# A change to a kernel

A Trainium2 kernel in Tile for eight cores. Each change is traced through the code before it is run; then its result is given, and at the end why.

## The inputs

From the reference program:

~~~python
D_MODEL = 1024
BATCH = 1
SEQ = 256
DEPTH = 2
N_Q_HEADS = 8
N_KV_HEADS = 2
HEAD_DIM = 128
Q_GROUP = N_Q_HEADS // N_KV_HEADS
ATTN_WIDTH = N_Q_HEADS * HEAD_DIM
KV_WIDTH = N_KV_HEADS * HEAD_DIM
ROPE_AXIS_DIM = HEAD_DIM // 2
ROPE_THETA = 10000.0
GRID_W = 64
Q_BLOCK = 128
LRU_WIDTH = D_MODEL
LRU_BLOCKS = 8
LRU_BLOCK_W = LRU_WIDTH // LRU_BLOCKS
CONV_WIDTH = 4
CONV_PAD_LEFT = 2
CONV_PAD_RIGHT = 1
LRU_C = 8.0
N_BRANCHES = 2
IN_WIDTH = ATTN_WIDTH + 2 * KV_WIDTH + 2 * LRU_WIDTH + N_BRANCHES * D_MODEL
D_FF = 2816
N_EXPERTS = 8
TOP_K = 2
EXPERT_FF = 3584
N_DENSE = (DEPTH + 1) // 2
N_MOE = DEPTH // 2
N_MOD = 6
NORM_EPS = 1e-6
kernel_name = "hybrid_rglru_gqa_axialrope_moe_encoder"
~~~

The reference program's inputs, by name, type and shape, before any split over the cores:

~~~text
x: bfloat16 [1, 256, 1024]
c: bfloat16 [1, 1024]
w_mod: bfloat16 [2, 1024, 6144]
b_mod: bfloat16 [2, 6144]
w_in: bfloat16 [2, 1024, 5632]
q_norm_gain: bfloat16 [2, 128]
k_norm_gain: bfloat16 [2, 128]
conv_w: bfloat16 [2, 4, 1024]
conv_b: bfloat16 [2, 1024]
lru_w_a: bfloat16 [2, 2, 8, 128, 128]
lru_b_a: bfloat16 [2, 2, 1024]
lru_w_x: bfloat16 [2, 2, 8, 128, 128]
lru_b_x: bfloat16 [2, 2, 1024]
lru_lambda: bfloat16 [2, 2, 1024]
w_o_attn: bfloat16 [2, 1024, 1024]
w_o_lru: bfloat16 [2, 1024, 1024]
w_out: bfloat16 [2, 1024, 1024]
ffn_w_gate: bfloat16 [1, 1024, 2816]
ffn_w_up: bfloat16 [1, 1024, 2816]
ffn_w_down: bfloat16 [1, 2816, 1024]
router_w: bfloat16 [1, 1024, 8]
router_b: bfloat16 [1, 8]
moe_w_gate: bfloat16 [1, 8, 1024, 3584]
moe_w_up: bfloat16 [1, 8, 1024, 3584]
moe_w_down: bfloat16 [1, 8, 3584, 1024]
final_gain: bfloat16 [1024]
~~~

## The kernel

This version passes the check below. Parts that the changes do not touch are left out, as marked.

~~~python
import math
import numpy as np
import ml_dtypes
import concourse.tile as tile
import concourse.bass as bass
from concourse import mybir
ALL = ("core_a", "core_b", "hbm")
BF = mybir.dt.bfloat16
F32 = mybir.dt.float32
ACT = mybir.ActivationFunctionType
OP = mybir.AluOpType
GROUPS = [list(range(8))]
EPS = 1e-6
P = 128
S = 256
def input_shard_spec():
    return {
        "w_mod": (None, None, ALL),
        "conv_w": (None, None, ALL),
        "conv_b": (None, ALL),
        "lru_w_a": (None, None, ALL, None, None),
        "lru_w_x": (None, None, ALL, None, None),
        "lru_b_a": (None, None, ALL),
        "lru_b_x": (None, None, ALL),
        "lru_lambda": (None, None, ALL),
        "w_o_attn": (None, None, ALL),
        "w_o_lru": (None, None, ALL),
        "w_out": (None, None, ALL),
# ... lines 29 to 37 stand in the diff
    inv = np.exp(-math.log(10000.0) * (2.0 * f / 64)).astype(np.float32)
    t = np.arange(256)
    ang = np.stack([(t // 64)[:, None] * inv, (t % 64)[:, None] * inv], axis=1)
    cos = np.stack([np.cos(ang)] * 2, axis=2).reshape(256, 128)
    sin = np.stack([-np.sin(ang), np.sin(ang)], axis=2).reshape(256, 128)
    cos = cos.reshape(2, 128, 128).transpose(1, 0, 2).reshape(128, 256)
    sin = sin.reshape(2, 128, 128).transpose(1, 0, 2).reshape(128, 256)
    ident = np.eye(128)
    ones = np.ones((128, 128))
    sel = np.zeros((128, 2, 32))
# ... lines 48 to 56 stand in the diff
    out = outs[0]
    V, A, G, T, SY = nc.vector, nc.scalar, nc.gpsimd, nc.tensor, nc.sync
    cb_np, cf_np = _consts()
    cbd = nc.inline_tensor(cb_np, name="cb_const")
    cfd = nc.inline_tensor(cf_np, name="cf_const")
    pid = nc.partition_id()
    from contextlib import ExitStack
# ... lines 64 to 98 stand in the diff
        rows2 = pb.tile([P, P], BF, name="rows2")
        xtok = pb.tile([P, 2, 1024], BF, name="hT", tag="hT", bufs=1)
        A.dma_start(out=cb[:], in_=cbd[:, :])
        A.dma_start(out=rows[0:8, :], in_=ins["c"].rearrange("o (k p) -> (o k) p", p=P))
        A.dma_start(out=rows[8:104, :], in_=ins["b_mod"].rearrange("l (k p) -> (l k) p", p=P))
        wmod = []
        for l in range(2):
            wm = pb.tile([P, 8, 768], BF, name=f"wmod{l}")
            wmod.append(wm)
        SY.dma_start(out=wmod[0][:, 0:4, :], in_=ins["w_mod"][0, 0:512].rearrange("(k p) f -> p k f", p=P))
        SY.dma_start(out=wmod[0][:, 4:8, :], in_=ins["w_mod"][0, 512:1024].rearrange("(k p) f -> p k f", p=P))
        A.dma_start(out=xtok[:], in_=ins["x"][0].rearrange("(t p) f -> p t f", p=P))
        A.dma_start(out=cf[:], in_=cfd[:, :])
        A.dma_start(out=rows2[0:8, :], in_=ins["conv_w"].rearrange("l j f -> (l j) f"))
        A.dma_start(out=rows2[8:10, :], in_=ins["conv_b"][:, :])
        A.dma_start(out=rows2[10:14, :], in_=ins["lru_b_a"].rearrange("l d f -> (l d) f"))
        A.dma_start(out=rows2[14:18, :], in_=ins["lru_b_x"].rearrange("l d f -> (l d) f"))
        A.dma_start(out=rows2[18:22, :], in_=ins["lru_lambda"].rearrange("l d f -> (l d) f"))
        grow = pb.tile([P, 2, 2, 128], BF, name="grow")
        A.dma_start(out=grow[:, 0], in_=ins["q_norm_gain"].rearrange("(o l) d -> o l d", o=1).broadcast_to([P, 2, 128]))
        A.dma_start(out=grow[:, 1], in_=ins["k_norm_gain"].rearrange("(o l) d -> o l d", o=1).broadcast_to([P, 2, 128]))
        def load_win(l):
            w = pb.tile([P, 8, 7, 128], BF, name="win", tag="win", bufs=1)
            kv = pid // 4
            for i, off in enumerate([pid * 128 + 1536, pid * 128, kv * 128 + 1024, kv * 128 + 1280,
                                     pid * 128 + 2560, pid * 128 + 3584, pid * 128 + 4608]):
                SY.dma_start(out=w[:, :, i, :], in_=ins["w_in"][l, :, bass.ds(off, 128)].rearrange("(k p) f -> p k f", p=P))
            return w
        def load_lru(l):
            w = pb.tile([P, 4, 128], BF, name="lruw", tag="lruw", bufs=2)
            SY.dma_start(out=w[:, 0:2, :], in_=ins["lru_w_a"][l, :, 0].rearrange("d i j -> i d j"))
            SY.dma_start(out=w[:, 2:4, :], in_=ins["lru_w_x"][l, :, 0].rearrange("d i j -> i d j"))
            return w
        def load_wo(l):
            w = pb.tile([P, 3, 8, 128], BF, name="wo", tag="wo", bufs=1)
            for i, n in enumerate(["w_o_attn", "w_o_lru", "w_out"]):
                SY.dma_start(out=w[:, i], in_=ins[n][l].rearrange("(k p) f -> p k f", p=P))
# ... lines 136 to 139 left out
        SY.dma_start(out=wmod[1][:, 0:4, :], in_=ins["w_mod"][1, 0:512].rearrange("(k p) f -> p k f", p=P))
        SY.dma_start(out=wmod[1][:, 4:8, :], in_=ins["w_mod"][1, 512:1024].rearrange("(k p) f -> p k f", p=P))
# ... lines 142 to 144 left out
        SY.dma_start(out=wfg[:], in_=ins["ffn_w_gate"][0].rearrange("(k p) f -> p k f", p=P))
        SY.dma_start(out=wfu[:], in_=ins["ffn_w_up"][0].rearrange("(k p) f -> p k f", p=P))
        SY.dma_start(out=wfd[:, 0:2, :], in_=ins["ffn_w_down"][0, 0:256].rearrange("(k p) f -> p k f", p=P))
        SY.dma_start(out=wfd[0:96, 2, :], in_=ins["ffn_w_down"][0, 256:352])
        pr = ps([P, 104], BF)
        T.transpose(pr[:], rows[0:104, :], ident[0:104, 0:104])
        vecs = pb.tile([P, 104], F32, name="vecs")
        V.tensor_copy(out=vecs[:], in_=pr[:])
        pr2 = ps([P, 22], BF)
        T.transpose(pr2[:], rows2[0:22, :], ident[0:22, 0:22])
        vec2 = pb.tile([P, 22], F32, name="vec2")
        V.tensor_copy(out=vec2[:], in_=pr2[:])
        cth = pb.tile([P, 8], F32, name="cth")
        A.activation(out=cth[:], in_=vecs[:, 0:8], func=ACT.Tanh, scale=0.5)
        cact2 = pb.tile([P, 8], F32, name="cact2")
        V.scalar_tensor_tensor(out=cact2[:], in0=cth[:], scalar=1.0, in1=vecs[:, 0:8], op0=OP.add, op1=OP.mult)
        cact = pb.tile([P, 8], BF, name="cact")
        V.tensor_scalar(out=cact[:], in0=cact2[:], scalar1=0.5, scalar2=None, op0=OP.mult)
        lam = vec2[:, 18:22]
        sp_a = pb.tile([P, 4], F32, name="sp_a")
        V.scalar_tensor_tensor(out=sp_a[:], in0=lam, scalar=-1.0, in1=lam, op0=OP.mult, op1=OP.min)
        sp_e = pb.tile([P, 4], F32, name="sp_e")
        A.activation(out=sp_e[:], in_=sp_a[:], func=ACT.Exp)
        sp_l = pb.tile([P, 4], F32, name="sp_l")
        A.activation(out=sp_l[:], in_=sp_e[:], func=ACT.Ln, bias=1.0)
        sp_m = pb.tile([P, 4], F32, name="sp_m")
        V.tensor_scalar(out=sp_m[:], in0=lam, scalar1=-1.0, scalar2=0.0, op0=OP.mult, op1=OP.max)
# ... lines 172 to 174 left out
        V.tensor_tensor(out=c4f, in0=sp_m[:], in1=sp_l[:], op=OP.add)
        V.tensor_scalar(out=c4f, in0=c4f, scalar1=4.0, scalar2=None, op0=OP.mult)
        V.tensor_scalar(out=c4n[:].rearrange("p l d -> p (l d)"), in0=c4f, scalar1=-1.0, scalar2=None, op0=OP.mult)
        c2 = pb.tile([P, 2, 2], F32, name="c2")
        c2b = pb.tile([P, 2, 2], F32, name="c2b")
        V.tensor_scalar(out=c2[:].rearrange("p l d -> p (l d)"), in0=c4f, scalar1=0.5, scalar2=None, op0=OP.mult)
        V.tensor_scalar(out=c2b[:].rearrange("p l d -> p (l d)"), in0=c4f, scalar1=0.5 * (1 + 1e-6), scalar2=None, op0=OP.mult)
        hb = pb.tile([P, 8], F32, name="hb")
        V.tensor_scalar(out=hb[:], in0=vec2[:, 10:18], scalar1=0.5, scalar2=None, op0=OP.mult)
        gcos = pb.tile([P, 2, 2, 2, 128], F32, name="gcos")
        gsin = pb.tile([P, 2, 2, 2, 128], F32, name="gsin")
        for l in range(2):
            for t in range(2):
                for i in range(2):
                    gr = grow[:, i, l, :]
                    G.tensor_tensor(out=gcos[:, l, t, i], in0=cosR[:, t * 128:(t + 1) * 128], in1=gr, op=OP.mult)
                    G.tensor_tensor(out=gsin[:, l, t, i].rearrange("p (a h f) -> p a h f", a=2, h=2),
# ... lines 192 to 194 left out
        for l in range(2):
            for j in range(4):
                G.tensor_scalar(out=diag[:, l, j], in0=ident, scalar1=vec2[:, 4 * l + j:4 * l + j + 1], scalar2=None, op0=OP.mult)
        def all_gather(dst, src, pattern="R p f -> S p R f"):
            with tc.collective(replica_groups=GROUPS, shared_outs=[dst], sems=1) as cc:
                (recv,) = cc.sems
                inc = cc.remote_dma_broadcast_einops(dst, src, remote_sem=recv, repeat=pattern)
                cc.wait_inc(recv, inc, acquire=[dst])
        def all_to_all(dst, src, pattern):
            with tc.collective(replica_groups=GROUPS, shared_outs=[dst], sems=1) as cc:
                (recv,) = cc.sems
                inc = cc.remote_dma_broadcast_einops(dst, src, remote_sem=recv, rearrange=pattern)
                cc.wait_inc(recv, inc, acquire=[dst])
        sc32, shT, gown = [], [], []
        def do_mod(l):
            pm = ps([P, 6])
            for j in range(6):
                for k in range(8):
                    T.matmul(pm[:, j:j + 1], wmod[l][:, k, j * 128:(j + 1) * 128], cact[:, k:k + 1], start=(k == 0), stop=(k == 7))
            mine = pb.tile([P, 6], F32, name=f"modmine{l}")
            V.tensor_copy(out=mine[:], in_=pm[:])
            raw = pb.tile([P, 8, 6], F32, name=f"modraw{l}")
            all_gather(raw[:], mine[:])
            m = modT[l]
            mf = m[:].rearrange("p a b -> p (a b)")
            V.tensor_tensor(out=mf, in0=raw[:].rearrange("p a b -> p (a b)"), in1=vecs[:, 8 + 48 * l:8 + 48 * (l + 1)], op=OP.add)
            s32 = pa.tile([P, 2, 8], F32, name=f"sc32_{l}")
            for i, ty in enumerate((1, 4)):
                V.tensor_scalar(out=s32[:, i, :], in0=mf[:, ty * 8:ty * 8 + 8], scalar1=1.0, scalar2=32.0, op0=OP.add, op1=OP.mult)
            sc32.append(s32)
            shT.append([mf[:, 0:8], mf[:, 24:32]])
            go = pa.tile([P, 6], F32, name=f"gown{l}")
            V.tensor_copy(out=go[:], in_=mf.rearrange("p (t k) -> p t k", k=8)[:, :, bass.ds(pid, 1)].rearrange("p t o -> p (t o)"))
            g1h = pa.tile([P, 1], F32, name=f"g1h{l}")
            V.tensor_scalar(out=g1h[:], in0=go[:, 2:3], scalar1=0.5, scalar2=None, op0=OP.mult)
            gown.append((g1h, go[:, 5:6]))
        do_mod(0)
        xT = pb.tile([P, 8, S], BF, name="xT", tag="xT", bufs=2)
        for k in range(8):
            pt = ps([P, S], BF)
            for t in range(2):
                T.transpose(pt[:, t * 128:(t + 1) * 128], xtok[:, t, k * 128:(k + 1) * 128], ident)
            if k % 2 == 0:
                V.tensor_copy(out=xT[:, k, :], in_=pt[:])
            else:
# ... lines 240 to 245 stand in the diff
            pcol = ps([P, 2])
            sq = pool.tile([P, 8, S], BF, name="sq", tag="mh", bufs=1)
            for k in range(8):
                if k % 2 == 0:
                    A.activation(out=sq[:, k], in_=x[:, k, :], func=ACT.Square)
                else:
                    V.tensor_tensor(out=sq[:, k], in0=x[:, k, :], in1=x[:, k, :], op=OP.mult)
            for t in range(2):
                for k in range(8):
                    T.matmul(pcol[:, t:t + 1], sq[:, k, t * 128:(t + 1) * 128], ones[:, 0:1], start=(k == 0), stop=(k == 7))
            rc = pool.tile([P, 2], F32, name="rc", tag="rc", bufs=2)
            V.tensor_scalar(out=rc[:], in0=pcol[:], scalar1=1024 * EPS, scalar2=None, op0=OP.add)
            rcol = pool.tile([P, 2], F32, name="rcol", tag="rcol", bufs=2)
            G.tensor_tensor(out=rcol[:], in0=rc[:], in1=mhalf, op=OP.pow)
            dg_ = pool.tile([P, 2, 128], F32, name="rdg", tag="rdg", bufs=1)
            for t in range(2):
                V.tensor_scalar(out=dg_[:, t], in0=identf, scalar1=rcol[:, t:t + 1], scalar2=None, op0=OP.mult)
            prow = ps([P, S])
            T.matmul(prow[:], onesf[:], dg_[:].rearrange("p t f -> p (t f)"), start=True, stop=True)
            rsb = pool.tile([P, S], F32, name="rsb", tag="rsb", bufs=2)
            V.tensor_copy(out=rsb[:], in_=prow[:])
            for k in range(8):
                t1 = pool.tile([P, S], F32, name="nt", tag="nt", bufs=2)
                V.scalar_tensor_tensor(out=t1[:], in0=x[:, k, :], scalar=sc32[l][:, which, k:k + 1], in1=rsb[:], op0=OP.mult, op1=OP.mult)
                A.activation(out=h[:, k, :], in_=t1[:], func=ACT.Identity, bias=shT[l][which][:, k:k + 1])
            return h, rsb
        share = {"h0": "T0", "h1": "T1", "g2": "t1_q", "g3": "t2_q",
                 "xg": "nt2", "m0": "gt0", "m1": "gt1"}
        def tmp(shape, dt, name, bufs=1):
            name = share.get(name, name)
            return pb.tile(shape, dt, name=name, tag=name, bufs=bufs)
        def mixer(l, x, win, wo):
            h, _ = norm_mod(pb, x, l, 0)
            def proj(i):
                p_ = ps([P, S])
                for k in range(8):
                    T.matmul(p_[:], win[:, k, i, :], h[:, k, :], start=(k == 0), stop=(k == 7))
                return p_
            pxr = proj(0)
            xrp = tmp([P, 260], BF, "xrp")
            G.memset(xrp[:, 0:2], 0.0)
            G.memset(xrp[:, 258:260], 0.0)
            V.tensor_copy(out=xrp[:, 2:258], in_=pxr[:])
            pc = ps([P, S])
            for j in range(4):
                T.matmul(pc[:], diag[:, l, j], xrp[:, j:j + 256], start=(j == 0), stop=(j == 3))
            xc = tmp([P, S], BF, "xc")
            V.tensor_scalar(out=xc[:], in0=pc[:], scalar1=vec2[:, 8 + l:9 + l], scalar2=None, op0=OP.add)
            vt = tmp([P, 2, 128], BF, "vt")
            qkr = tmp([P, 2, 2, 128], BF, "qkr")
            for t in range(2):
                pq = ps([P, 3, 128])
                for k in range(8):
                    T.matmul(pq[:].rearrange("p a f -> p (a f)"), h[:, k, t * 128:(t + 1) * 128],
                             win[:, k, 1:4, :].rearrange("p a f -> p (a f)"), start=(k == 0), stop=(k == 7))
                A.activation(out=vt[:, t], in_=pq[:, 2], func=ACT.Copy)
                s2 = tmp([P, 2], F32, "s2", 2)
                jk = tmp([P, 128], BF, "jk", 2)
                for i in range(2):
                    A.activation(out=jk[:], in_=pq[:, i], func=ACT.Square, accum_out=s2[:, i:i + 1])
                V.tensor_scalar(out=s2[:], in0=s2[:], scalar1=1.0 / 128, scalar2=EPS, op0=OP.mult, op1=OP.add)
                r2 = tmp([P, 2], F32, "r2", 2)
                G.tensor_tensor(out=r2[:], in0=s2[:], in1=mhalf, op=OP.pow)
                qn = tmp([P, 2, 128], F32, "qn", 2)
                for i in range(2):
                    V.tensor_scalar(out=qn[:, i], in0=pq[:, i], scalar1=r2[:, i:i + 1], scalar2=None, op0=OP.mult)
                t1 = tmp([P, 2, 128], F32, "t1_q")
                V.tensor_tensor(out=t1[:], in0=qn[:], in1=gcos[:, l, t], op=OP.mult)
                t2 = tmp([P, 2, 128], F32, "t2_q")
# ... lines 315 to 336 left out
            pt = tmp([P, 2, S], BF, "pT")
            ptp = [ps([P, S], BF) for _ in range(2)]
            for t in range(2):
# ... lines 340 to 343 left out
                nb = tmp([P, 1], F32, "nb", 2)
# ... lines 345 to 349 left out
                V.reciprocal(out=rs_[:], in_=sm[:])
                pn = tmp([P, S], BF, "pn", 2)
                V.tensor_scalar(out=pn[:], in0=pe[:], scalar1=rs_[:], scalar2=None, op0=OP.mult)
                for c in range(2):
                    T.transpose(ptp[c][:, t * 128:(t + 1) * 128], pn[:, c * 128:(c + 1) * 128], ident)
            for c in range(2):
                V.tensor_copy(out=pt[:, c], in_=ptp[c][:])
            po = ps([P, S])
            for c in range(2):
                T.matmul(po[:], vt[:, c], pt[:, c], start=(c == 0), stop=(c == 1))
            ot = tmp([P, S], BF, "ot")
            A.activation(out=ot[:], in_=po[:], func=ACT.Copy)
            ag_o = pb.tile([P, 8, S], BF, name="ag_o", tag="ag_o", bufs=1)
            all_gather(ag_o[:], ot[:])
            hs = []
            for d in range(2):
                a_ = tmp([P, S], F32, f"a{d}")
                A.activation(out=a_[:], in_=thr[d][:], func=ACT.Exp, scale=c4n[:, l, d:d + 1], bias=c4n[:, l, d:d + 1])
                Tt = tmp([P, S], F32, f"T{d}")
                A.activation(out=Tt[:], in_=thr[d][:], func=ACT.Tanh, scale=c2[:, l, d:d + 1], bias=c2b[:, l, d:d + 1])
                sT = tmp([P, S], F32, f"thr{d}")
                A.activation(out=sT[:], in_=Tt[:], func=ACT.Sqrt)
                v_ = thi[d]
                V.scalar_tensor_tensor(out=v_[:], in0=thi[d][:], scalar=1.0, in1=xc[:], op0=OP.add, op1=OP.mult)
                V.scalar_tensor_tensor(out=sT[:], in0=a_[:], scalar=1.0, in1=sT[:], op0=OP.add, op1=OP.mult)
                u_ = tmp([P, S], F32, f"u{d}")
                V.tensor_tensor(out=u_[:], in0=sT[:], in1=v_[:], op=OP.mult)
                h_ = tmp([P, S], F32, f"h{d}")
                if d == 0:
                    V.tensor_tensor_scan(out=h_[:], data0=a_[:], data1=u_[:], initial=0.0, op0=OP.mult, op1=OP.add)
                else:
                    V.tensor_tensor_scan(out=h_[:, ::-1], data0=a_[:, ::-1], data1=u_[:, ::-1], initial=0.0, op0=OP.mult, op1=OP.add)
                hs.append(h_)
            pg = proj(4)
            xg = tmp([P, S], F32, "xg")
            A.activation(out=xg[:], in_=pg[:], func=ACT.Copy)
            g2 = tmp([P, S], F32, "g2")
            A.activation(out=g2[:], in_=pg[:], func=ACT.Square, scale=math.sqrt(0.044715))
            g3 = tmp([P, S], F32, "g3")
            V.scalar_tensor_tensor(out=g3[:], in0=g2[:], scalar=1.0, in1=xg[:], op0=OP.add, op1=OP.mult)
            gth = tmp([P, S], F32, "gth")
            A.activation(out=gth[:], in_=g3[:], func=ACT.Tanh, scale=math.sqrt(2.0 / math.pi))
            gl = tmp([P, S], F32, "gl")
            V.scalar_tensor_tensor(out=gl[:], in0=gth[:], scalar=1.0, in1=xg[:], op0=OP.add, op1=OP.mult)
            hsum = tmp([P, S], F32, "hsum")
            G.tensor_tensor(out=hsum[:], in0=hs[0][:], in1=hs[1][:], op=OP.add)
            yl = tmp([P, S], BF, "yl")
            V.scalar_tensor_tensor(out=yl[:], in0=hsum[:], scalar=0.25, in1=gl[:], op0=OP.mult, op1=OP.mult)
            ag_l = pb.tile([P, 8, S], BF, name="ag_l", tag="ag_l", bufs=1)
            all_gather(ag_l[:], yl[:])
            gts = []
            for i in range(2):
                pg_ = proj(5 + i)
                t_ = tmp([P, S], F32, f"gt{i}")
                A.activation(out=t_[:], in_=pg_[:], func=ACT.Tanh, scale=0.5)
                gts.append(t_)
            ms = []
            for i, ag in enumerate((ag_o, ag_l)):
                py = ps([P, S])
                for k in range(8):
                    T.matmul(py[:], wo[:, i, k, :], ag[:, k, :], start=(k == 0), stop=(k == 7))
                m_ = gts[i]
                V.scalar_tensor_tensor(out=m_[:], in0=gts[i][:], scalar=1.0, in1=py[:], op0=OP.add, op1=OP.mult)
                ms.append(m_)
            mg = tmp([P, S], BF, "mg")
            V.tensor_tensor(out=mg[:], in0=ms[0][:], in1=ms[1][:], op=OP.add)
            ag_m = pb.tile([P, 8, S], BF, name="ag_o", tag="ag_o", bufs=1)
            all_gather(ag_m[:], mg[:])
# ... lines 418 to 438 stand in the diff
            w_ = 128 if j < 2 else 96
            pg = ps([P, S])
            pu = ps([P, S])
            for p_, wt in ((pg, wfg), (pu, wfu)):
                for k in range(8):
                    T.matmul(p_[0:w_, :], wt[:, k, j * 128:j * 128 + w_], h[:, k, :], start=(k == 0), stop=(k == 7))
            th = tmp([P, S], F32, "fth", 2)
            A.activation(out=th[0:w_], in_=pg[0:w_], func=ACT.Tanh, scale=0.5)
            t1 = tmp([P, S], F32, "ft1", 2)
            V.scalar_tensor_tensor(out=t1[0:w_], in0=th[0:w_], scalar=1.0, in1=pg[0:w_], op0=OP.add, op1=OP.mult)
            V.scalar_tensor_tensor(out=hid[0:w_, j, :], in0=t1[0:w_], scalar=0.5, in1=pu[0:w_], op0=OP.mult, op1=OP.mult)
        part = pb.tile([P, 8, S], BF, name="hT", tag="hT", bufs=1)
        for o in range(8):
            pd = ps([P, S])
            for j in range(3):
                w_ = 128 if j < 2 else 96
                T.matmul(pd[:], wfd[0:w_, j, o * 128:(o + 1) * 128], hid[0:w_, j, :], start=(j == 0), stop=(j == 2))
            if o % 2 == 0:
                V.tensor_copy(out=part[:, o, :], in_=pd[:])
            else:
                A.activation(out=part[:, o, :], in_=pd[:], func=ACT.Copy)
        rcv = pb.tile([P, 8, S], BF, name="ag_l", tag="ag_l", bufs=1)
        all_to_all(rcv[:], part[:], "R p S f -> S p R f")
        psum = ps([P, S])
# ... lines 463 to 539 stand in the diff
            px = ps([32, 512], BF)
            pgx = ps([32, 512])
            for kk in range(4):
                k = hf * 4 + kk
                T.transpose(px[:, kk * 128:(kk + 1) * 128], xo[:, k, :], ident)
                dg = pd_.tile([P, P], F32, name="dg", tag="dg", bufs=2)
                V.tensor_scalar(out=dg[:], in0=identf, scalar1=modT[1][:].rearrange("p a b -> p (a b)")[:, 40 + k:41 + k], scalar2=None, op0=OP.mult)
                T.matmul(pgx[:, kk * 128:(kk + 1) * 128], onesf[:, 0:32], dg[:], start=True, stop=True)
            V.tensor_copy(out=xr_[:, hf * 512:(hf + 1) * 512], in_=px[:])
            V.tensor_copy(out=g2r[:, hf * 512:(hf + 1) * 512], in_=pgx[:])
        xf = pd_.tile([32, 1024], F32, name="xf")
        st = pd_.tile([32, 2], F32, name="st")
        junk = pd_.tile([32, 1024], F32, name="junk")
        for hf in range(2):
            pf = ps([32, 512])
            for t in range(2):
                T.matmul(pf[:], sel[:, t, :], yr[:, t, hf * 512:(hf + 1) * 512], start=(t == 0), stop=(t == 1))
            sl = slice(hf * 512, (hf + 1) * 512)
            V.tensor_tensor(out=xf[:, sl], in0=pf[:], in1=g2r[:, sl], op=OP.mult)
            V.tensor_tensor(out=xf[:, sl], in0=xf[:, sl], in1=xr_[:, sl], op=OP.add)
            A.activation(out=junk[:, sl], in_=xf[:, sl], func=ACT.Square, accum_out=st[:, hf:hf + 1])
        rf = pd_.tile([32, 1], F32, name="rf")
        V.tensor_tensor(out=rf[:], in0=st[:, 0:1], in1=st[:, 1:2], op=OP.add)
        V.tensor_scalar(out=rf[:], in0=rf[:], scalar1=1.0 / 1024, scalar2=EPS, op0=OP.mult, op1=OP.add)
        G.tensor_tensor(out=rf[:], in0=rf[:], in1=mhalf[0:32, 0:1], op=OP.pow)
        fo = pd_.tile([32, 1024], BF, name="fo")
        V.scalar_tensor_tensor(out=fo[:], in0=xf[:], scalar=rf[:], in1=gain_bc[:], op0=OP.mult, op1=OP.mult)
        fall = pd_.tile([32, 8, 1024], BF, name="fall")
        all_gather(fall[:], fo[:])
        SY.dma_start(out=out[0].rearrange("(r p) f -> p r f", p=32), in_=fall[:])
~~~

## The check

Each version is built for the chip and then run in the instruction-level simulator with its race detector on. The run must end, and the outputs must be finite and agree with the reference within bounds. A version can fail by a data race, a semaphore race, a deadlock, NaN or inf, wrong values, a read of memory that it has not written, or a refusal by the build. The simulator fills memory that was never written with NaN and refuses most reads of bytes that still belong to an earlier tile. Tile gives a tile its slot at its first write; tiles of one tag take their slots in the order in which the code first writes them, while other ready work may be reordered; a deadlock over slots is found when the kernel is built. The race detector takes semaphore waits and drains, with what follows from them, as order. Queue order serves between TensorE's matmuls and transposes, except in the row-tile case below; on another engine it does not order a compute instruction's write after an earlier compute instruction's read, whatever the distance. It also counts as data races, when nothing orders them, two engines on one PSUM bank and 32-partition quadrant, reads included; two matmuls from different row tiles of one tiling mode into one bank and quadrant; and two Pool instructions in which different Q7 cores both read or both write the same 16 partitions, the cores being counted from each operand's start partition. A wait on an engine's compute instruction covers its earlier compute instructions. Most reads of SBUF or PSUM bytes last written under another tensor's name are refused, padding included.

## Change 1, to the kernel above

~~~diff
--- before.py
+++ after.py
@@ -29,9 +29,9 @@
         "ffn_w_gate": (None, None, ALL),
         "ffn_w_up": (None, None, ALL),
         "ffn_w_down": (None, ALL, None),
-        "moe_w_gate": (None, ALL, None, None),
-        "moe_w_up": (None, ALL, None, None),
-        "moe_w_down": (None, ALL, None, None),
+        "moe_w_gate": (None, ("core_a",), None, ("core_b", "hbm")),
+        "moe_w_up": (None, ("core_a",), None, ("core_b", "hbm")),
+        "moe_w_down": (None, ("core_a",), ("core_b", "hbm"), None),
     }
 def _consts():
     f = np.arange(32)
@@ -48,9 +48,14 @@
     for p in range(128):
         for tt in range(2):
             sel[p, tt, (p % 16) * 2 + tt] = 1.0
-    cb = np.concatenate([ident, ones, sel.reshape(128, 64)], axis=1).astype(ml_dtypes.bfloat16)
-    iota8 = np.tile(np.arange(8), (128, 1))
-    cf = np.concatenate([cos, sin, ident, iota8, np.full((128, 2), -0.5)], axis=1).astype(np.float32)
+    before = np.triu(np.ones((128, 128)), 1)
+    cb = np.concatenate([ident, ones, sel.reshape(128, 64), before], axis=1).astype(ml_dtypes.bfloat16)
+    iota8 = np.arange(8)
+    slot1 = np.arange(256) + 1
+    e4 = np.arange(4)
+    jj = np.repeat(np.arange(7), 4)
+    rowc = np.concatenate([slot1, 64 * e4 + 1, 192 - 64 * e4, np.ones(4), jj])
+    cf = np.concatenate([cos, sin, ident, np.tile(iota8, (128, 1)), np.full((128, 2), -0.5), np.tile(rowc, (128, 1))], axis=1).astype(np.float32)
     return cb, cf
 def kernel(tc, ins, outs):
     nc = tc.nc
@@ -64,35 +69,31 @@
     with ExitStack() as es:
         es.enter_context(nc.allow_low_precision("bf16 operands"))
         pa = es.enter_context(tc.sbuf_pool(name="pa", bufs=1))
-        pp = es.enter_context(tc.psum_pool(name="pp", bufs=8))
+        pp = es.enter_context(tc.psum_pool(name="pp", bufs=4))
         def ps(shape, dt=F32):
             return pp.tile(shape, dt, name="ps", tag="ps")
         def pst(pool, shape, dt, name, bufs=None):
             return pool.tile(shape, dt, name=name, tag=name, bufs=bufs) if bufs else pool.tile(shape, dt, name=name, tag=name)
-        cb = pa.tile([P, 320], BF, name="cb")
-        cf = pa.tile([P, 650], F32, name="cf")
+        cb = pa.tile([P, 448], BF, name="cb")
+        cf = pa.tile([P, 946], F32, name="cf")
         ident, ones = cb[:, 0:128], cb[:, 128:256]
         sel = cb[:, 256:320].rearrange("p (t m) -> p t m", t=2)
         cosR, sinR, identf, iota8, mhalf = cf[:, 0:256], cf[:, 256:512], cf[:, 512:640], cf[:, 640:648], cf[:, 648:650]
+        before = cb[:, 320:448]
+        iotaS, slotA, slotD, ones4, jc = cf[:, 650:906], cf[:, 906:910], cf[:, 910:914], cf[:, 914:918], cf[:, 918:946]
         onesf = pa.tile([P, P], F32, name="onesf")
         G.memset(onesf[:], 1.0)
         gain_bc = None
         modT = [pa.tile([P, 8, 6], F32, name=f"modT{l}") for l in range(2)]
         NROW = 8 + 96 + 2 * (4 + 1 + 2 + 2 + 2) + 4
         xown = [pa.tile([P, S], F32, name=f"xown{i}") for i in range(2)]
-        moeW = []
-        for j in range(7):
-            moeW.append(pa.tile([P, 4096], BF, name=f"mw{j}"))
-        def moe_src(i):
-            j, r = divmod(i, 2)
-            if i < 14:
-                w = ins["moe_w_gate"] if r == 0 else ins["moe_w_up"]
-                return w[0, 0, :, j * 512:(j + 1) * 512].rearrange("(k p) f -> p k f", p=P)
-            j = i - 14
-            return ins["moe_w_down"][0, 0, j * 512:(j + 1) * 512, :].rearrange("(k p) f -> p k f", p=P)
+        Wg = pa.tile([P, 4, 8, 896], BF, name="Wg")
+        x3k = pa.tile([P, 8, S], BF, name="x3k")
+        rwhl = pa.tile([P, 2, 8, 8], BF, name="rwhl")
+        lcst = pa.tile([P, 8], F32, name="lcst")
         def moe_load(i, t):
-            kk = 8 if i < 14 else 4
-            return SY.dma_start(out=t[:].rearrange("p (k f) -> p k f", k=kk), in_=moe_src(i))
+            e, w = i % 4, ("moe_w_gate", "moe_w_up", "moe_w_down")[i // 4]
+            return SY.dma_start(out=t[:, e], in_=ins[w][0, e].rearrange("(k p) f -> p k f", p=P))
         pb_cm = tc.sbuf_pool(name="pb", bufs=1)
         pb = pb_cm.__enter__()
         rows = pb.tile([P, P], BF, name="rows")
@@ -240,6 +241,26 @@
                 A.activation(out=xT[:, k, :], in_=pt[:], func=ACT.Copy)
         V.tensor_copy(out=xown[0][:], in_=xT[:, bass.ds(pid, 1), :].rearrange("p o t -> p (o t)"))
         do_mod(1)
+        rwt = pb.tile([P, 8, 8], BF, name="rwt")
+        A.dma_start(out=rwt[:], in_=ins["router_w"][0].rearrange("(k p) e -> p k e", p=P))
+        rbt = pb.tile([P, 8], BF, name="rbt")
+        A.dma_start(out=rbt[:], in_=ins["router_b"].broadcast_to([P, 8]))
+        m1f = modT[1][:].rearrange("p a b -> p (a b)")
+        sc2p = pa.tile([P, 8], F32, name="sc2p")
+        V.tensor_scalar(out=sc2p[:], in0=m1f[:, 32:40], scalar1=1.0, scalar2=None, op0=OP.add)
+        rwf = pb.tile([P, 8, 8], F32, name="rwf")
+        V.tensor_tensor(out=rwf[:], in0=rwt[:], in1=sc2p[:].rearrange("p (k o) -> p k o", o=1).broadcast_to([P, 8, 8]), op=OP.mult)
+        V.tensor_copy(out=rwhl[:, 0], in_=rwf[:])
+        V.tensor_tensor(out=rwhl[:, 1], in0=rwf[:], in1=rwhl[:, 0], op=OP.subtract)
+        rsh = pb.tile([P, 8, 8], F32, name="rsh")
+        V.tensor_tensor(out=rsh[:], in0=rwt[:], in1=m1f[:, 24:32].rearrange("p (k o) -> p k o", o=1).broadcast_to([P, 8, 8]), op=OP.mult)
+        rss = pb.tile([P, 8], F32, name="rss")
+        V.reduce_sum(out=rss[:], in_=rsh[:].rearrange("p k e -> p e k"), axis=mybir.AxisListType.X)
+        plc = ps([P, 8])
+        T.matmul(plc[:], onesf[:], rss[:], start=True, stop=True)
+        V.tensor_tensor(out=lcst[:], in0=plc[:], in1=rbt[:], op=OP.add)
+        giota = pa.tile([P, 4], F32, name="giota")
+        V.tensor_copy(out=giota[:], in_=iota8[:, bass.ds((pid // 4) * 4, 4)])
         cur = [0]
         def norm_mod(pool, x, l, which):
             h = pool.tile([P, 8, S], BF, name="hT", tag="hT", bufs=1)
@@ -418,21 +439,22 @@
             pm = ps([P, S])
             for k in range(8):
                 T.matmul(pm[:], wo[:, 2, k, :], ag_m[:, k, :], start=(k == 0), stop=(k == 7))
-            return update(pm, gown[l][0][:])
-        def update(psum, g, pool=None):
+            return update(pm, gown[l][0][:], x3k if l == 1 else None)
+        def update(psum, g, nx=None):
             src, dst = xown[cur[0]], xown[1 - cur[0]]
             V.scalar_tensor_tensor(out=dst[:], in0=psum[:], scalar=g, in1=src[:], op0=OP.mult, op1=OP.add)
             xb = tmp([P, S], BF, "xb")
             V.tensor_copy(out=xb[:], in_=dst[:])
             cur[0] = 1 - cur[0]
-            nx = (pool or pb).tile([P, 8, S], BF, name="xT", tag="xT", bufs=2)
+            if nx is None:
+                nx = pb.tile([P, 8, S], BF, name="xT", tag="xT", bufs=2)
             all_gather(nx[:], xb[:])
             return nx
         x1 = mixer(0, xT, win, wo)
         win1 = load_win(1)
         wo1 = load_wo(1)
-        for i in range(7):
-            moe_load(i, moeW[i])
+        for i in range(4):
+            moe_load(i, Wg)
         h, _ = norm_mod(pb, x1, 0, 1)
         hid = pb.tile([P, 3, S], BF, name="fhid")
         for j in range(3):
@@ -463,77 +485,194 @@
         for r in range(8):
             T.matmul(psum[:], ident, rcv[:, r, :], start=(r == 0), stop=(r == 7))
         x2 = update(psum, gown[0][1])
-        x3 = mixer(1, x2, win1, wo1)
-        x3k = pa.tile([P, 8, S], BF, name="x3k")
-        G.tensor_copy(out=x3k[:], in_=x3[:])
+        mixer(1, x2, win1, wo1)
         pb_cm.__exit__(None, None, None)
         pc_cm = tc.sbuf_pool(name="pc", bufs=1, reuse_waits="tile")
         pc_ = pc_cm.__enter__()
-        for i in range(7, 21):
-            t = pc_.tile([P, 4096], BF, name=f"mw{i}")
-            moeW.append(t)
-            moe_load(i, t)
-        rwt = pc_.tile([P, 8, 8], BF, name="rwt")
-        SY.dma_start(out=rwt[:], in_=ins["router_w"][0].rearrange("(k p) e -> p k e", p=P))
-        rbt = pc_.tile([P, 8], BF, name="rbt")
-        SY.dma_start(out=rbt[:], in_=ins["router_b"].broadcast_to([P, 8]))
-        h, _ = norm_mod(pc_, x3k, 1, 1)
-        hp = h[:].rearrange("p k (q t) -> p k t q", t=2)
-        cw = pc_.tile([P, 2], F32, name="cw")
-        for t in range(2):
-            pl = ps([P, 8])
-            for k in range(8):
-                T.matmul(pl[:], hp[:, k, t], rwt[:, k, :], start=(k == 0), stop=(k == 7))
-            lg = pc_.tile([P, 8], F32, name="lg", tag="lg", bufs=1)
-            V.tensor_tensor(out=lg[:], in0=pl[:], in1=rbt[:], op=OP.add)
-            m8 = pc_.tile([P, 8], F32, name="m8", tag="m8", bufs=1)
-            V.max(out=m8[:], in_=lg[:])
-            ix = pc_.tile([P, 8], mybir.dt.uint32, name="ix", tag="ix", bufs=2)
-            V.max_index(out=ix[:], in_max=m8[:], in_values=lg[:])
-            ixf = pc_.tile([P, 2], F32, name="ixf", tag="ixf", bufs=2)
-            V.tensor_copy(out=ixf[:], in_=ix[:, 0:2])
-            nm = pc_.tile([P, 1], F32, name="nm", tag="nm", bufs=2)
-            V.tensor_scalar(out=nm[:], in0=m8[:, 0:1], scalar1=-1.0, scalar2=None, op0=OP.mult)
-            ee = pc_.tile([P, 2], F32, name="ee", tag="ee", bufs=2)
-            es_ = pc_.tile([P, 1], F32, name="es", tag="es", bufs=2)
-            A.activation(out=ee[:], in_=m8[:, 0:2], func=ACT.Exp, bias=nm[:], accum_out=es_[:])
-            V.reciprocal(out=es_[:], in_=es_[:])
-            hit = pc_.tile([P, 2], F32, name="hit", tag="hit", bufs=2)
-            V.tensor_scalar(out=hit[:], in0=ixf[:], scalar1=iota8[:, bass.ds(pid, 1)], scalar2=es_[:], op0=OP.is_equal, op1=OP.mult)
-            V.tensor_tensor(out=hit[:], in0=hit[:], in1=ee[:], op=OP.mult)
-            V.reduce_sum(out=cw[:, t:t + 1], in_=hit[:], axis=mybir.AxisListType.X)
+        def ct(shape, dt, name, bufs=1):
+            return pc_.tile(shape, dt, name=name, tag=name, bufs=bufs)
+        Wu = pc_.tile([P, 4, 8, 896], BF, name="Wu")
+        Wd = pc_.tile([P, 4, 7, 1024], BF, name="Wd")
+        for i in range(8):
+            moe_load((4, 8, 5, 9, 6, 10, 7, 11)[i], Wd if i % 2 else Wu)
         xo = pa.tile([P, 8, 32], BF, name="xo")
         V.tensor_copy(out=xo[:], in_=x3k[:, :, bass.ds(pid * 32, 32)])
-        mh = pc_.tile([P, 28, S], BF, name="mh", tag="mh", bufs=1)
-        for jj in range(7):
-            wg = moeW[2 * jj][:].rearrange("p (k f) -> p k f", k=8)
-            wu = moeW[2 * jj + 1][:].rearrange("p (k f) -> p k f", k=8)
-            for q in range(4):
-                pg = ps([P, S])
-                pu = ps([P, S])
-                for p_, wt in ((pg, wg), (pu, wu)):
+        xp = x3k[:].rearrange("p k (q t) -> p k t q", t=2)
+        pl = ps([P, 2, 8])
+        for t in range(2):
+            for i in range(2):
+                for k in range(8):
+                    T.matmul(pl[:, t], xp[:, k, t], rwhl[:, i, k], start=(i == 0 and k == 0), stop=(i == 1 and k == 7))
+        ss = ct([P, 2], F32, "ss")
+        ptk = []
+        jk = ct([P, 1024], BF, "jk")
+        for t in range(2):
+            p_ = ps([P, 1024], BF)
+            for k in range(8):
+                T.transpose(p_[:, k * 128:(k + 1) * 128], xp[:, k, t], ident)
+            A.activation(out=jk[:], in_=p_[:], func=ACT.Square, accum_out=ss[:, t:t + 1])
+            ptk.append(p_)
+        V.tensor_scalar(out=ss[:], in0=ss[:], scalar1=1.0 / 1024, scalar2=EPS, op0=OP.mult, op1=OP.add)
+        rs = ct([P, 2], F32, "rs")
+        G.tensor_tensor(out=rs[:], in0=ss[:], in1=mhalf, op=OP.pow)
+        xtk = ct([P, 2, 1024], BF, "xtk")
+        lg = ct([P, 2, 8], F32, "lg")
+        m8 = ct([P, 2, 8], F32, "m8")
+        ix = ct([P, 2, 8], mybir.dt.uint32, "ix")
+        for t in range(2):
+            V.scalar_tensor_tensor(out=lg[:, t], in0=pl[:, t], scalar=rs[:, t:t + 1], in1=lcst[:], op0=OP.mult, op1=OP.add)
+            V.max(out=m8[:, t], in_=lg[:, t])
+            V.max_index(out=ix[:, t], in_max=m8[:, t], in_values=lg[:, t])
+            A.activation(out=xtk[:, t], in_=ptk[t][:], func=ACT.Copy, scale=rs[:, t:t + 1])
+        ixf = ct([P, 2, 2], F32, "ixf")
+        V.tensor_copy(out=ixf[:], in_=ix[:, :, 0:2])
+        hit = ct([P, 2, 2, 4], BF, "hit")
+        for i in range(2):
+            V.tensor_tensor(out=hit[:, i], in0=giota[:].rearrange("p (o e) -> p o e", o=1).broadcast_to([P, 2, 4]),
+                            in1=ixf[:, :, i:i + 1].broadcast_to([P, 2, 4]), op=OP.is_equal)
+        M = ct([P, 2, 4], BF, "M")
+        V.tensor_tensor(out=M[:], in0=hit[:, 0], in1=hit[:, 1], op=OP.add)
+        pcm = ps([P, 3, 4])
+        T.matmul(pcm[:, 0], before, M[:, 0], start=True, stop=True)
+        T.matmul(pcm[:, 1], ones, M[:, 0], start=True, stop=False)
+        T.matmul(pcm[:, 1], before, M[:, 1], start=False, stop=True)
+        T.matmul(pcm[:, 2], ones, M[:, 0], start=True, stop=False)
+        T.matmul(pcm[:, 2], ones, M[:, 1], start=False, stop=True)
+        nb = ct([P, 4], F32, "nb")
+        V.tensor_scalar(out=nb[:], in0=pcm[:, 2], scalar1=64.0, scalar2=None, op0=OP.is_gt)
+        for lim in (128.0, 192.0):
+            V.scalar_tensor_tensor(out=nb[:], in0=pcm[:, 2], scalar=lim, in1=nb[:], op0=OP.is_gt, op1=OP.add)
+        cinc = ct([P, 4], F32, "cinc")
+        V.tensor_tensor_scan(out=cinc[:], data0=ones4, data1=nb[:], initial=0.0, op0=OP.mult, op1=OP.add)
+        dd = ct([P, 4], F32, "dd")
+        V.tensor_tensor(out=dd[:], in0=cinc[:], in1=nb[:], op=OP.subtract)
+        V.scalar_tensor_tensor(out=dd[:], in0=dd[:], scalar=64.0, in1=slotD, op0=OP.mult, op1=OP.add)
+        def o24(a):
+            return a.rearrange("p (o e) -> p o e", o=1).broadcast_to([P, 2, 4])
+        s1 = ct([P, 2, 4], F32, "s1")
+        V.scalar_tensor_tensor(out=s1[:], in0=pcm[:, 0:2], scalar=64.0, in1=o24(dd[:]), op0=OP.is_ge, op1=OP.mult)
+        V.tensor_tensor(out=s1[:], in0=s1[:], in1=pcm[:, 0:2], op=OP.add)
+        V.tensor_tensor(out=s1[:], in0=s1[:], in1=o24(slotA), op=OP.add)
+        V.tensor_tensor(out=s1[:], in0=s1[:], in1=M[:], op=OP.mult)
+        def b64(a):
+            return a.rearrange("p t (e o) -> p t e o", o=1).broadcast_to([P, 2, 4, 64])
+        oh = ct([P, 2, 4, 64], BF, "oh")
+        iS4 = iotaS.rearrange("p (o e s) -> p o e s", o=1, e=4)
+        for t in range(2):
+            V.tensor_tensor(out=oh[:, t:t + 1], in0=iS4, in1=s1[:, t:t + 1].rearrange("p t (e o) -> p t e o", o=1).broadcast_to([P, 1, 4, 64]), op=OP.is_equal)
+        df = ct([P, 2, 1], F32, "df")
+        V.tensor_tensor(out=df[:], in0=m8[:, :, 0:1], in1=m8[:, :, 1:2], op=OP.subtract)
+        dth = ct([P, 2, 1], F32, "dth")
+        A.activation(out=dth[:], in_=df[:], func=ACT.Tanh, scale=0.5)
+        cw = ct([P, 2, 4], F32, "cw")
+        V.tensor_tensor(out=cw[:], in0=hit[:, 0], in1=hit[:, 1], op=OP.subtract)
+        V.tensor_tensor(out=cw[:], in0=cw[:], in1=dth[:].broadcast_to([P, 2, 4]), op=OP.mult)
+        V.tensor_tensor(out=cw[:], in0=cw[:], in1=M[:], op=OP.add)
+        V.tensor_scalar(out=cw[:], in0=cw[:], scalar1=0.25, scalar2=None, op0=OP.mult)
+        ej = ct([1, 7, 4], F32, "ej")
+        V.tensor_tensor(out=ej[:], in0=cinc[0:1, :].rearrange("p (o e) -> p o e", o=1).broadcast_to([1, 7, 4]),
+                        in1=jc[0:1, :].rearrange("p (j e) -> p j e", j=7), op=OP.is_le)
+        er = ct([1, 8], F32, "er")
+        V.reduce_sum(out=er[:, 1:8], in_=ej[:], axis=mybir.AxisListType.X)
+        V.tensor_scalar(out=er[:, 1:8], in0=er[:, 1:8], scalar1=3.0, scalar2=None, op0=OP.min)
+        V.tensor_copy(out=er[:, 0:1], in_=cinc[0:1, 3:4])
+        il = ct([1, 8], mybir.dt.int32, "il")
+        V.tensor_copy(out=il[:], in_=er[:])
+        sh2 = m1f[:, 24:32]
+        def modulate(dst, src, k):
+            if k % 2 == 0:
+                A.activation(out=dst, in_=src, func=ACT.Identity, scale=sc2p[:, k:k + 1], bias=sh2[:, k:k + 1])
+            else:
+                V.tensor_scalar(out=dst, in0=src, scalar1=sc2p[:, k:k + 1], scalar2=sh2[:, k:k + 1], op0=OP.mult, op1=OP.add)
+        acc = [[pp.tile([P, 512], F32, name="acc", tag="acc", bufs=4) for _ in range(2)] for _ in range(2)]
+        def transposed_weights(w, dst, n):
+            p_ = ps([64, n, 2, 128], BF)
+            for e in range(n):
+                for t in range(2):
+                    T.transpose(p_[:, e, t], w[:, t, e], ident)
+            V.tensor_copy(out=dst, in_=p_[:])
+        hs = ct([P, 8, 256], BF, "hs")
+        for kk in range(4):
+            pgt = ps([P, 2, 256])
+            for i in range(2):
+                k = 2 * kk + i
+                for t in range(2):
+                    T.matmul(pgt[:, i], xtk[:, t, k * 128:(k + 1) * 128], oh[:, t].rearrange("p e s -> p (e s)"), start=(t == 0), stop=(t == 1))
+            for i in range(2):
+                modulate(hs[:, 2 * kk + i], pgt[:, i], 2 * kk + i)
+        cwo = ct([P, 2, 4, 64], BF, "cwo")
+        V.tensor_tensor(out=cwo[:], in0=oh[:], in1=b64(cw[:]), op=OP.mult)
+        C = ct([64, 4, 2, 128], BF, "C")
+        transposed_weights(cwo, C[:], 4)
+        def expert(wg, wu, wd, h, c, first, last):
+            pg = ps([P, 7, 64])
+            pu = ps([P, 7, 64])
+            for p_, w in ((pg, wg), (pu, wu)):
+                for j in range(7):
                     for k in range(8):
-                        T.matmul(p_[:], wt[:, k, q * 128:(q + 1) * 128], h[:, k, :], start=(k == 0), stop=(k == 7))
-                th = pc_.tile([P, S], F32, name="fth", tag="fth", bufs=2)
-                A.activation(out=th[:], in_=pg[:], func=ACT.Tanh, scale=0.5)
-                t1 = pc_.tile([P, S], F32, name="ft1", tag="ft1", bufs=2)
-                V.scalar_tensor_tensor(out=t1[:], in0=th[:], scalar=1.0, in1=pg[:], op0=OP.add, op1=OP.mult)
-                V.scalar_tensor_tensor(out=mh[:, 4 * jj + q, :], in0=t1[:], scalar=0.5, in1=pu[:], op0=OP.mult, op1=OP.mult)
-        mhp = mh[:].rearrange("p k (q t) -> p k t q", t=2)
-        py = [[ps([P, 512]) for _ in range(2)] for _ in range(2)]
-        yp = x3k[:].rearrange("p k s -> p (k s)").rearrange("p (t f) -> p t f", t=2)
+                        T.matmul(p_[:, j], w(k, j), h(k), start=(k == 0), stop=(k == 7))
+            th = ct([P, 7, 64], F32, "mth")
+            A.activation(out=th[:], in_=pg[:], func=ACT.Tanh, scale=0.5)
+            t1 = ct([P, 7, 64], F32, "mt1")
+            V.scalar_tensor_tensor(out=t1[:], in0=th[:], scalar=1.0, in1=pg[:], op0=OP.add, op1=OP.mult)
+            hid = ct([P, 7, 64], BF, "hid", 2)
+            V.tensor_tensor(out=hid[:], in0=t1[:], in1=pu[:], op=OP.mult)
+            py = ps([P, 8, 64])
+            for d in range(8):
+                for j in range(7):
+                    T.matmul(py[:, d], wd(j, d), hid[:, j], start=(j == 0), stop=(j == 6))
+            yT = ct([P, 8, 64], BF, "yT", 2)
+            A.activation(out=yT[:], in_=py[:], func=ACT.Copy)
+            pt = ps([64, 1024], BF)
+            for d in range(8):
+                T.transpose(pt[:, d * 128:(d + 1) * 128], yT[:, d], ident)
+            ys = ct([64, 1024], BF, "ys", 2)
+            A.activation(out=ys[:, 0:512], in_=pt[:, 0:512], func=ACT.Copy)
+            V.tensor_copy(out=ys[:, 512:1024], in_=pt[:, 512:1024])
+            for t in range(2):
+                for hf in range(2):
+                    T.matmul(acc[t][hf][:], c[:, t], ys[:, hf * 512:(hf + 1) * 512], start=first, stop=last)
+        for e in range(4):
+            expert(lambda k, j: Wg[:, e, k, j * 128:(j + 1) * 128], lambda k, j: Wu[:, e, k, j * 128:(j + 1) * 128],
+                   lambda j, d: Wd[:, e, j, d * 128:(d + 1) * 128], lambda k: hs[:, k, e * 64:(e + 1) * 64], C[:, e], e == 0, e == 3)
+        ET = mybir.EngineType
+        nov = nc.values_load(il[0:1, 0:1], engines=[ET.PE, ET.Activation, ET.DVE, ET.Pool], min_val=0, max_val=7)
+        ehot = [nc.values_load(il[0:1, 1 + j:2 + j], engines=[ET.PE, ET.DVE], min_val=0, max_val=3) for j in range(7)]
+        def overflow(j):
+            if j == 7:
+                return
+            with tc.If(nov > j):
+                e = bass.ds(ehot[j], 1)
+                oj = ct([P, 2, 1, 64], BF, "oj")
+                V.scalar_tensor_tensor(out=oj[:], in0=s1[:, :, e].rearrange("p t (e o) -> p t e o", o=1).broadcast_to([P, 2, 1, 64]), scalar=-(256.0 + 64 * j),
+                                       in1=iotaS[:, 0:64].rearrange("p (o e s) -> p o e s", o=1, e=1).broadcast_to([P, 2, 1, 64]), op0=OP.add, op1=OP.is_equal)
+                cj = ct([P, 2, 1, 64], BF, "cj")
+                V.tensor_tensor(out=cj[:], in0=oj[:], in1=cw[:, :, e].rearrange("p t (e o) -> p t e o", o=1).broadcast_to([P, 2, 1, 64]), op=OP.mult)
+                hj = ct([P, 8, 64], BF, "hj")
+                pgt = ps([P, 8, 64])
+                for k in range(8):
+                    for t in range(2):
+                        T.matmul(pgt[:, k], xtk[:, t, k * 128:(k + 1) * 128], oj[:, t, 0], start=(t == 0), stop=(t == 1))
+                for k in range(8):
+                    modulate(hj[:, k], pgt[:, k], k)
+                cT = ct([64, 1, 2, 128], BF, "cT")
+                transposed_weights(cj, cT[:], 1)
+                expert(lambda k, i: Wg[:, e, k, i * 128:(i + 1) * 128].rearrange("p o f -> p (o f)"),
+                       lambda k, i: Wu[:, e, k, i * 128:(i + 1) * 128].rearrange("p o f -> p (o f)"),
+                       lambda i, d: Wd[:, e, i, d * 128:(d + 1) * 128].rearrange("p o f -> p (o f)"),
+                       lambda k: hj[:, k], cT[:, 0], False, True)
+                overflow(j + 1)
+        overflow(0)
+        yp = pa.tile([P, 2, 1024], BF, name="yp")
         for t in range(2):
-            for hf in range(2):
-                for ch in range(28):
-                    wd = moeW[14 + ch // 4][:].rearrange("p (k f) -> p k f", k=4)
-                    T.matmul(py[t][hf][:], mhp[:, ch, t], wd[:, ch % 4, hf * 512:(hf + 1) * 512], start=(ch == 0), stop=(ch == 27))
-                V.tensor_scalar(out=yp[:, t, hf * 512:(hf + 1) * 512], in0=py[t][hf][:], scalar1=cw[:, t:t + 1], scalar2=None, op0=OP.mult)
+            V.tensor_copy(out=yp[:, t, 0:512], in_=acc[t][0][:])
+            A.activation(out=yp[:, t, 512:1024], in_=acc[t][1][:], func=ACT.Copy)
         pc_cm.__exit__(None, None, None)
         pd_ = es.enter_context(tc.sbuf_pool(name="pd", bufs=1, reuse_waits="tile"))
         gain_bc = pd_.tile([32, 1024], BF, name="gain_bc")
         SY.dma_start(out=gain_bc[:], in_=ins["final_gain"].rearrange("(o f) -> o f", o=1).broadcast_to([32, 1024]))
         yr = pd_.tile([P, 2, 1024], BF, name="yr")
-        all_to_all(yr[:], yp, "R (S b) t f -> S (R b) t f")
+        all_to_all(yr[:], yp[:], "R (S b) t f -> S (R b) t f")
         xr_ = pd_.tile([32, 1024], F32, name="xr_")
         g2r = pd_.tile([32, 1024], F32, name="g2r")
         for hf in range(2):
~~~

### Trace

1. Hunks in order.
- Shard spec: experts split over `core_a`, FF over `("core_b", "hbm")`.
- `_consts`: `cb` gains `before`, `cf` gains 296 columns.
- After `do_mod(1)`: router weights are prepared in `pb`; `sc2p` and `giota` go in `pa`.
- `update`: takes a destination, and layer 1 gathers into `x3k`.
- MoE: `Wu`, `Wd`, routing, slots of 64, four experts, nested `tc.If` overflow, `acc` tag of 4 banks, and `yp` as a new `pa` tile.
- `all_to_all`: its source is now `yp[:]`.

2. Weight shapes. FF 3584/4 = 896 and 8/2 = 4 experts per core if `core_a` has two values, which matches `giota` at `(pid // 4) * 4`. Gate source [1024, 896] gives k=8 and fits `Wg[:, e]` [P,8,896]. Down source [896, 1024] gives k=7 and fits `Wd[:, e]`. The load order `(4, 8, 5, 9, ...)` sends even trips (4..7) to `Wu` and odd trips (8..11) to `Wd`. It closes.

3. Constant columns. `cb`: 128+128+64+128 = 448. `cf`: 256+256+128+8+2 = 650, plus 256+4+4+4+28 = 296, giving 946. The slices 650:906, 906:910, 910:914, 914:918 and 918:946 agree.

4. PSUM. Is eight banks exceeded? 4 `ps` + 4 `acc` = 8. The largest `ps` tiles, [P,1024] BF, [64,4,2,128] BF and [P,8,64] F32 among them, are each 2048 bytes. Slot cycle: the mixer's `ptp` pair and a further tile stay below four in the printed lines (315-336 and 340-343 are left out). In the MoE, `pl`, two `ptk` and `pcm` make four. `pl` is freed by `lg`, `ptk` by `xtk`, and neither read needs a later `ps` tile. `expert` uses `pg`, `pu`, `py`, `pt`, with the first two read before `pt` is needed. No cycle is printed.

5. Accumulation bits. In `pl`, `pcm`, `pg` and `py`, several groups share a bank, but each group ends before the next `start=True`. The PSUM page of the Trainium skill says such a start clears bits, not data, so finished columns survive. Each `acc` tile has its own bank: expert 0 starts it, experts 1 to 3 add, and overflow uses `first=False`. On the bits it closes.

6. Slot arithmetic. `before[p,m]=1` for m>p, so `pcm[:,0]` is the rank among earlier tokens, and `pcm[:,1]` adds the total of t=0. Rank 0 of expert 2 gets 64*2+1 = 129, which `iotaS` holds first in block 2. Rank 64 with offset 0 gets 64+(192-128)+129 = 257, and overflow 0 subtracts 256 to give 1. The last rank of a block, 127, gives 320, hence 64. `nb` counts >64, >128, >192. The sum over experts is at most floor((512+4*63)/64)-4 = 7 blocks, matching seven `ehot` values and the return at `j == 7`. `ej` counts experts with `cinc <= j`, which is the owner.

7. Weights. For the first choice, (1+tanh(df/2))*0.25 is half the softmax weight; for the second, (1-tanh)*0.25. `hid` drops the former 0.5, so t1*pu is twice SiLU(gate)*up, and the product is right. Empty slots have zero columns in `cwo`, so the modulated shift there contributes nothing.

8. Router. x·(w(1+scale))*rs plus `lcst` = sum(shift*w)+b equals the old logits; the hi/lo split keeps the weights accurate. `rwt` and `rbt` are written by DMA before use. `x3k` is written by `all_gather` in `update` before `xo` and `xp` read it. It closes.

9. Operand rules. Vector instructions with PSUM have one PSUM tensor: `lg` takes `pl` with SBUF `lcst`; `s1` takes `pcm` with `dd`; `hid` takes `pu` with SBUF `t1`. In the MoE part Pool computes only on `ss`/`mhalf`. The dynamic `e` is used on PE and DVE, the engines named for `ehot`; `nov` also covers Activation. Scalar and Vector both read halves of `pt` and of `pgt`, which would be a bank collision in one cycle, but Tile serializes two engines on one bank of one tensor. Matmuls with K=64 start at partition 0. It closes.

10. SBUF while `pc` is open. Does the new allocation still fit? Unpadded bytes per partition.
- `pa`: `cb` 896, `cf` 3784, `onesf` 512, `modT` 384, `xown` 2048, `Wg` 4*8*896*2 = 57344, `x3k` 4096, `rwhl` 256, `lcst` 32, `sc32` 128, `gown` 48, `g1h` 8, `sc2p` 32, `giota` 16, `xo` 512, `yp` 4096. Sum 74192.
- `pc`, large tiles: `Wu`+`Wd` 114688; `jk` 2048, `xtk` 4096, `oh` 1024, `hs` 4096, `cwo` 1024, `C` 2048, `mth`+`mt1` 3584, `hid` 1792, `yT` 2048, `ys` 4096, `oj`+`cj` 512, `hj` 1024, `cT` 512: 27904. Small tiles: 576. Sum 143168.
- Total 217360.

The SBUF page of the Trainium skill puts usable space near 208 KiB per partition, 212992 bytes. The total is about 4368 above that.

11. Is the count resolved by the passing version? There, `pa` is 640+2600+512+384+2048+57344+4096+184+512 = 68320. `pc` is 114688 plus `hT` 4096, `mh` 14336, `rdg` 1024, `rsb` and `nt` 4096, `fth` and `ft1` 4096, and small tiles near 376, about 142712. The total is about 211032, which fits with under 2 KiB spare. The old code also viewed `x3k` as `yp`; the new code allocates 4096 bytes instead. The wider constants and router tiles in `pa` add nearly 1.8 KiB more.

12. Can slots overlap? All these tags are distinct within `pa` and `pc`. `yp` is created in `pa`, so it does not take `pc` space after release. `reuse_waits="tile"` concerns the space of the closed `pb`, not sharing inside `pc`. Left-out lines could only add tiles. The `pb` phase is also nearly full: visible old tiles come to roughly 140 KB plus `pa`, and `pa` grows under it too.

13. Weighing. Routing, operand rules and write-before-read close on the printed lines. The one fault is the space total, as far as these steps found; it holds on every schedule and is met when the kernel is built. The remaining doubt is the exact usable limit, given only as approximate. The forecast is a refusal for lack of SBUF space.

Verdict before the run: the build refuses it (chance of passing: 37 in 100).

### Result

The version was refused by the build.

~~~text
ValueError: Not enough space for pool "pb" with 140.53125 kb per partition, max_allocated=0 in MemoryType.SB. There was 135.28125 kb per partition left
Pool allocated at kernel.py:114
~~~

## Why change 1 failed

Another version passed the same check. Against the failing version (the hunks that bear on the fault; 2 others are left out):

~~~diff
--- before.py
+++ after.py
@@ -464,9 +464,9 @@
             for p_, wt in ((pg, wfg), (pu, wfu)):
                 for k in range(8):
                     T.matmul(p_[0:w_, :], wt[:, k, j * 128:j * 128 + w_], h[:, k, :], start=(k == 0), stop=(k == 7))
-            th = tmp([P, S], F32, "fth", 2)
+            th = tmp([P, S], F32, "fth")
             A.activation(out=th[0:w_], in_=pg[0:w_], func=ACT.Tanh, scale=0.5)
-            t1 = tmp([P, S], F32, "ft1", 2)
+            t1 = tmp([P, S], F32, "ft1")
             V.scalar_tensor_tensor(out=t1[0:w_], in0=th[0:w_], scalar=1.0, in1=pg[0:w_], op0=OP.add, op1=OP.mult)
             V.scalar_tensor_tensor(out=hid[0:w_, j, :], in0=t1[0:w_], scalar=0.5, in1=pu[0:w_], op0=OP.mult, op1=OP.mult)
         part = pb.tile([P, 8, S], BF, name="hT", tag="hT", bufs=1)
@@ -505,17 +505,16 @@
                     T.matmul(pl[:, t], xp[:, k, t], rwhl[:, i, k], start=(i == 0 and k == 0), stop=(i == 1 and k == 7))
         ss = ct([P, 2], F32, "ss")
         ptk = []
-        jk = ct([P, 1024], BF, "jk")
+        xtk = ct([P, 2, 1024], BF, "xtk")
         for t in range(2):
             p_ = ps([P, 1024], BF)
             for k in range(8):
                 T.transpose(p_[:, k * 128:(k + 1) * 128], xp[:, k, t], ident)
-            A.activation(out=jk[:], in_=p_[:], func=ACT.Square, accum_out=ss[:, t:t + 1])
+            A.activation(out=xtk[:, t], in_=p_[:], func=ACT.Square, accum_out=ss[:, t:t + 1])
             ptk.append(p_)
         V.tensor_scalar(out=ss[:], in0=ss[:], scalar1=1.0 / 1024, scalar2=EPS, op0=OP.mult, op1=OP.add)
         rs = ct([P, 2], F32, "rs")
         G.tensor_tensor(out=rs[:], in0=ss[:], in1=mhalf, op=OP.pow)
-        xtk = ct([P, 2, 1024], BF, "xtk")
         lg = ct([P, 2, 8], F32, "lg")
         m8 = ct([P, 2, 8], F32, "m8")
         ix = ct([P, 2, 8], mybir.dt.uint32, "ix")
@@ -660,10 +659,15 @@
                 expert(lambda k, i: Wg[:, e, k, i * 128:(i + 1) * 128].rearrange("p o f -> p (o f)"),
                        lambda k, i: Wu[:, e, k, i * 128:(i + 1) * 128].rearrange("p o f -> p (o f)"),
                        lambda i, d: Wd[:, e, i, d * 128:(d + 1) * 128].rearrange("p o f -> p (o f)"),
-                       lambda k: hj[:, k], cT[:, 0], False, True)
+                       lambda k: hj[:, k], cT[:, 0], False, False)
                 overflow(j + 1)
         overflow(0)
-        yp = pa.tile([P, 2, 1024], BF, name="yp")
+        zr = ct([1, 512], BF, "zr")
+        G.memset(zr[:], 0.0)
+        for t in range(2):
+            for hf in range(2):
+                T.matmul(acc[t][hf][:], zr[:, 0:128], zr[:], start=False, stop=True)
+        yp = x3k[:].rearrange("p k s -> p (k s)").rearrange("p (t f) -> p t f", t=2)
         for t in range(2):
             V.tensor_copy(out=yp[:, t, 0:512], in_=acc[t][0][:])
             A.activation(out=yp[:, t, 512:1024], in_=acc[t][1][:], func=ACT.Copy)
~~~

The rule comes from the message: SBUF pool `pb` needs 140.53125 KiB per partition and only 135.28125 KiB is left, so it is short by 5.25 KiB, or 5376 bytes.

`pa` is charged for its whole life, so tiles written late also narrow `pb`. Its printed tiles add to 74192 bytes, against 68320 before. `yp = pa.tile([P, 2, 1024], BF, name="yp")` adds 4096 of that. `cb`, `cf`, `rwhl`, `lcst`, `sc2p` and `giota` add 1776. The change also puts `rwt`, `rbt`, `rwf`, `rsh` and `rss` into `pb`, about 704 bytes with padding. Growth near 6.6 KB outran what the passing kernel had spare, which the message implies was about 1.2 KB.

The repair makes `yp` a view of `x3k` again (4096 bytes) and gives `fth` and `ft1` one slot each (2048 bytes). That is 6144 bytes against 5376, a real cure. Using `xtk` in place of `jk` saves 2048 bytes in `pc`, where `zr` costs 1024. By the printed shapes `pc` was also too large, about 140.0 KiB against the same 135.28125, a fault the message does not reach (not run).

On a chip. The build refuses this version, so no program exists and nothing reaches a chip.

The trace in hindsight. The forecast was right, but the decisive step named a different pool. Step 10 added `pa` and `pc` and found about 4368 bytes too many; its sums recount correctly, 74192 and 143168. The build reported `pb` first.

Step 12 is false in "The `pb` phase is also nearly full": `pb` needs 140.53125 KiB with 135.28125 left, so it is over by 5.25 KiB. Its "roughly 140 KB" was right but was never set against the space left, and part of `pb` stands in left-out lines. Step 13's "The one fault is the space total" therefore pointed at `pc`, which is a second overflow by the printed shapes; the repair trims it too.

The message does not state the limit itself, but the 138528 bytes it leaves and the printed 74192 of `pa` make 212720, close to the 212992 that step 10 used. It leaves the routing, PSUM and operand steps untested.

To carry over. When a change adds tiles to a pool that stays open across several phases, set the grown pool against each later pool in turn, earliest first, and include the tiles the change adds to that later pool. Here the sum for `pb` decided the build before the sum for `pc` was reached.
